# A change to a kernel

A Trainium2 kernel in raw Bass. Each change is traced through the code before it is run; then its result is given, and at the end why.

## The inputs

From the reference program:

~~~python
D_MODEL = 1024
BATCH = 1
SEQ = 512
DEPTH = 1
PLE_DIM = 256
ATTN_HEADS = 8
ATTN_HEAD_DIM = 64
ATTN_WIDTH = ATTN_HEADS * ATTN_HEAD_DIM
Q_BLOCK = 128
CONV_WIDTH = ATTN_WIDTH
CONV_K = 3
N_BRANCH = 2
PEER_HEADS = 8
PEER_NKEYS = 128
PEER_N_EXPERTS = PEER_NKEYS * PEER_NKEYS
PEER_QDIM = 256
PEER_HALF = PEER_QDIM // 2
PEER_TOPK = 16
TOKEN_CHUNK = 128
EPS = 1e-6
IN_SIZES = [ATTN_WIDTH, ATTN_WIDTH, ATTN_WIDTH, ATTN_HEADS,
            CONV_WIDTH, CONV_WIDTH, CONV_WIDTH, D_MODEL, D_MODEL]
IN_TOTAL = sum(IN_SIZES)
IN_SPLITS = np.cumsum(IN_SIZES)[:-1].tolist()
kernel_name = "fox_shortconv_peer_hybrid"
_drawn_inputs = setup_inputs
def setup_inputs(seed: int = 0) -> dict:
    key = jax.random.key(seed)
    ks = jax.random.split(key, 20)
    D = D_MODEL
    f32 = jnp.float32
    nrm = lambda k, shape, s: jax.random.normal(k, shape, f32) * s
    return {
        "x": nrm(ks[0], (BATCH, SEQ, D), 1.0),
        "p": nrm(ks[1], (DEPTH, BATCH, SEQ, PLE_DIM), 1.0),
        "g_mix": 1.0 + nrm(ks[2], (DEPTH, D), 0.02),
        "w_in": nrm(ks[3], (DEPTH, D, IN_TOTAL), D ** -0.5),
        "b_f": jax.random.uniform(ks[4], (DEPTH, ATTN_HEADS), f32, 1.0, 6.0),
        "conv_w": nrm(ks[5], (DEPTH, CONV_K, CONV_WIDTH), CONV_K ** -0.5),
        "w_branch": nrm(ks[6], (DEPTH, N_BRANCH, ATTN_WIDTH, D), ATTN_WIDTH ** -0.5),
        "w_out": nrm(ks[7], (DEPTH, D, D), D ** -0.5),
        "g_ffn": 1.0 + nrm(ks[8], (DEPTH, D), 0.02),
        "w_peer_q": nrm(ks[9], (DEPTH, D, PEER_HEADS, PEER_QDIM), D ** -0.5),
        "peer_k1": nrm(ks[10], (DEPTH, PEER_HEADS, PEER_NKEYS, PEER_HALF), PEER_HALF ** -0.5),
        "peer_k2": nrm(ks[11], (DEPTH, PEER_HEADS, PEER_NKEYS, PEER_HALF), PEER_HALF ** -0.5),
        "peer_u": nrm(ks[12], (DEPTH, PEER_N_EXPERTS, D), D ** -0.5),
        "peer_v": nrm(ks[13], (DEPTH, PEER_N_EXPERTS, D), PEER_HEADS ** -0.5),
        "g_ple": 1.0 + nrm(ks[14], (DEPTH, D), 0.02),
        "w_ple_gate": nrm(ks[15], (DEPTH, D, D), D ** -0.5),
        "w_ple_proj": nrm(ks[16], (DEPTH, PLE_DIM, D), PLE_DIM ** -0.5),
        "g_final": 1.0 + nrm(ks[17], (D,), 0.02),
    }
def setup_inputs(seed=0):
    import zlib
    import numpy as np
    out = dict(_drawn_inputs(seed))
    spreads = {}
    factors = {'g_ple': 42.925, 'g_final': 8.249}
    for name, (base, spread) in spreads.items():
        noise = np.random.default_rng([zlib.crc32(name.encode()), seed]).standard_normal(out[name].shape)
        drawn = base * np.exp(spread * noise) if base else spread * noise
        out[name] = __import__('jax').numpy.asarray(drawn.astype(out[name].dtype))
    for name, factor in factors.items():
        out[name] = (out[name] * factor).astype(out[name].dtype)
    return out
~~~

## The kernel

This version passes the check below. Parts that the changes do not touch are left out, as marked.

~~~python
from contextlib import ExitStack
import concourse.bass as bass
from concourse import mybir
F32 = mybir.dt.float32
F32R = mybir.dt.float32r
BF16 = mybir.dt.bfloat16
U32 = mybir.dt.uint32
ALU = mybir.AluOpType
ACT = mybir.ActivationFunctionType
AX = mybir.AxisListType
P = 128
T = 512
TT = T // P
D = 1024
DC = D // P
HEADS = 8
PAIRS = HEADS // 2
HD = 64
# ... lines 19 to 21 left out
PH = 8
NK = 128
TOPK = 16
HK = PH * TOPK
EPS = 1e-6
MASKED = -3.0e38
UW = 1024
# ... lines 29 to 34 left out
U_PQ = U_OUT + DC
N_PQ = 2 * PH
PLAIN_PQ = 3
U_DENSE = U_PQ + N_PQ
# ... lines 39 to 44 left out
LEAD = 4
# ... lines 46 to 49 left out
LAST = 4
RING = 8
TILE_ORDER = (1, 2, 3, 0)
BATCH = 16
# ... lines 54 to 56 left out
U_V0 = U_DENSE + NK
U_PLE = U_DENSE + 2 * NK
U_GATE = U_PLE + 3
N_UNITS = U_GATE + DC
END_ORDER = (1, 2, 0, 3)
RAW = 4
SL = 8
STEPS = [(half, i, 0, T) for half in range(2) for i in range(TT)]
STEPS[-1:] = [(1, TT - 1, 0, T // 2), (1, TT - 1, T // 2, T)]
# ... lines 66 to 70 left out
def pair_share(pair, s):
    start, n = sum(PAIR_CHUNKS[:pair]), PAIR_CHUNKS[pair]
    ahead = AHEAD if pair == 0 else 0
    def before(s):
        return start if s == 0 else start + ahead + (n - ahead) * s // (2 * TT)
    return range(before(s), before(s + 1))
GT = 32
CH = T // GT
ZERO = 1024
ZEROS = NK * DENSE // ZERO
# ... lines 81 to 89 stand in the diff
    return [k for k in range(HK) if BATCH // 2 + k * 7 // 8 == step]
def batch_at(step):
    return [b for b in range(BATCHES) if BATCH // 2 + 3 + BATCH * 7 // 8 * b == step]
def low_by_dve(n):
# ... lines 94 to 103 stand in the diff
A11, A12, A22, S1, S2, S3, S4 = range(7)
T1, T2, T3, T4 = range(4)
def paired(n):
    return U_DENSE + PAIR_U <= n < U_DENSE + PAIR_END
def pair_of(n):
    return (n - U_DENSE - PAIR_U) // 2
def highs_before(n):
    return sum(not paired(k) for k in range(n))
def kept_before(u):
    return sum(not paired(U_DENSE + k) for k in range(u))
def peer_block_kernel(nc, xT, pT, stream, w_f, b_f, conv_w, gains, keysT, gate_dram, gelu_dram, outT):
    ctx = ExitStack()
    with ctx:
        def sb(name, shape, dt, where=ctx):
            return where.enter_context(nc.sbuf_tensor(name, shape, dt))
        score_dram = nc.dram_tensor("score_dram", (NK, P, T), F32, kind="Internal").ap()
        gates = nc.dram_tensor("gates", (P, NK, DENSE), F32, kind="Internal").ap()
        def sem(name):
            return ctx.enter_context(nc.semaphore(name))
# ... lines 123 to 126 left out
        tokens.close()
        rows = sb("rows", [P, ROWS, D], F32)
        raw = sb("raw", [P, RAW, UW], F32)
        wh = sb("wh", [P, SL, UW], F32R)
# ... lines 131 to 144 stand in the diff
        attn_h = sb("attn_h", [P, CC, T], F32R, mix)
        attn_l = sb("attn_l", [P, CC, T], F32R, mix)
        conv_h = sb("conv_h", [P, CC, T], F32R, mix)
# ... lines 148 to 185 left out
        pick_w = sb("pick_w", [P, HK], F32)
        ssq2 = sb("ssq2", [P, TT], F32)
        std2 = sb("std2", [P, TT], F32)
# ... lines 189 to 196 stand in the diff
        zeros = sb("zeros", [P, ZERO], F32, rt)
        keys = sb("keys", [P, N_PQ, NK], F32, rt)
        qT = gout[:, 2:4, :]
# ... lines 200 to 206 stand in the diff
        plain.close()
        rs = ExitStack()
        cand = sb("cand", [P, PH, TOPK, TOPK], F32, rs)
        i12b = sb("i12b", [P, N_PQ, TOPK], BF16, rs)
        top = sb("top", [P, PH, TOPK], F32, rs)
        topj = sb("topj", [P, PH, TOPK], U32, rs)
# ... lines 213 to 219 left out
        rt.close()
# ... lines 221 to 231 left out
        sparse_sum = sb("sparse_sum", [P, D], F32, ex)
# ... lines 233 to 239 left out
        squares = sb("squares", [P, D], F32, pl)
# ... lines 241 to 244 left out
        pairs = [ctx.enter_context(nc.psum_tensor(f"pair{b}", [P, D], F32)) for b in range(4)]
        psum = [pairs[b // 2][:, b % 2 * T:(b % 2 + 1) * T] for b in range(8)]
# ... lines 247 to 253 left out
        unit_used = sem("unit_used")
        consts = sem("consts")
# ... lines 256 to 259 left out
        std_ready = sem("std_ready")
# ... lines 261 to 295 left out
        sc_out = sem("sc_out")
# ... lines 297 to 307 left out
        th_done = sem("th_done")
        tl_done = sem("tl_done")
        sums_ready = sem("sums_ready")
# ... lines 311 to 316 stand in the diff
        picks_in = [sem(f"picks_in{i}") for i in range(BATCHES)]
        rows_in = [sem(f"rows_in{i}") for i in range(ROWS)]
        pick_ready = sem("pick_ready")
# ... lines 320 to 341 left out
        std3_ready = sem("std3_ready")
# ... lines 343 to 353 left out
        wsplit = sem("wsplit")
# ... lines 355 to 367 left out
        def wait_low(eng, n):
            if paired(n):
                eng.wait_ge(pair_lo, 4 * pair_of(n) + 2)
            elif low_by_dve(n):
                eng.wait_ge(low_own, lows_before(n + 1, True))
            else:
                eng.wait_ge(lo_done, lows_before(n + 1, False))
        @block.sync
        def _(sp):
            def load_x(i):
                sp.dma_start(x[:, 2 * i:2 * i + 2, :], xT[2 * i:2 * i + 2].rearrange("c p t -> p c t")).then_inc(x_in[i], 16)
            def load_block(b):
                if b >= IN_BUFS:
                    sp.wait_ge(w_done, b - IN_BUFS + 1)
                elif b == 0:
                    sp.wait_ge(unit_used, U_DENSE + PAIR_END)
# ... lines 384 to 393 left out
            for n in range(N_UNITS):
                m = n - U_V0
# ... lines 396 to 406 left out
                elif U_PLE < n < U_GATE:
                    sp.dma_start(raw[:, n % RAW, :], stream[U_PLE + 5 * (n - U_PLE - 1)]).then_inc(raw_in[n % RAW], 16)
                elif n >= U_GATE:
                    half, kk = divmod(n - U_GATE, 4)
                    first = U_PLE + 5 * half + 1
                    part = stream[first:first + 4, :, 2 * P * kk:2 * P * (kk + 1)]
                    sp.dma_start(raw[:, n % RAW, :].rearrange("p (j w) -> p j w", j=4),
                                 part.rearrange("j p w -> p j w")).then_inc(raw_in[n % RAW], 16)
# ... lines 415 to 422 left out
            for i in range(4):
                sp.wait_ge(stored[i], 32)
        @block.gpsimd
# ... lines 426 to 432 stand in the diff
            pool.wait_ge(consts, 6)
            nc.gpsimd.affine_select(out=ident[:], in_=ident[:], compare_op=ALU.not_equal, fill=1.0, base=0,
                                    pattern=[[-1, P]], channel_multiplier=1).then_inc(consts2, 1)
            nc.gpsimd.affine_select(out=tri[:], in_=tri[:], compare_op=ALU.is_ge, fill=0.0, base=0,
                                    pattern=[[1, T]], channel_multiplier=-1).then_inc(consts2, 1)
            nc.gpsimd.affine_select(out=mask[:], in_=mask[:], compare_op=ALU.is_ge, fill=MASKED, base=0,
                                    pattern=[[-1, P]], channel_multiplier=1).then_inc(consts2, 1)
            nc.gpsimd.iota(iota_nk[:], pattern=[[1, NK]], base=0, channel_multiplier=0,
# ... lines 441 to 447 stand in the diff
                    return
                pool.wait_ge(hi_done, n + 1)
# ... lines 450 to 455 stand in the diff
                    pool.wait_ge(zero_out, 16 * ZEROS)
                if i % TOPK == 0:
                    pool.wait_ge(gates_ready, PH * r + h + 1)
# ... lines 459 to 465 stand in the diff
            for n in range(U_PQ + SL - 1):
                low(n)
            pool.wait_ge(unit_used, U_PQ)
            nc.gpsimd.memset(zeros[:], 0.0).then_inc(zero_set, 1)
            for n in range(U_PQ + SL - 1, U_DENSE + SL):
                low(n)
            for u in range(POOL_U):
                low(U_DENSE + u + SL)
# ... lines 474 to 486 left out
            pool.wait_ge(unit_used, U_V0)
            for i in range(4):
                pool.wait_ge(score_kept[i], 16 * (NK // 4))
            for step in range(NK):
                if step >= 1:
                    pool.wait_ge(unit_used, U_V0 + step)
# ... lines 493 to 497 left out
        def _(pe):
# ... lines 499 to 502 left out
            def w(part, n, c):
                return part[:, n % SL, c * P:(c + 1) * P]
            def project(n, bank, c0=0, c1=DC):
# ... lines 506 to 509 left out
                if c1 == DC:
                    last.then_inc(unit_used, 1)
                return last
            def project_pair(n, bank, chunks_ready, before):
                wait_low(pe, n + 1)
                for c in range(DC):
                    pe.wait_ge(chunks_ready, before + c + 1)
                    for k in range(2):
                        last = three(psum[bank + k][:], w(wh, n + k, c), w(wl, n + k, c), hh[:, c, :], hl[:, c, :],
                                     c == 0, c == DC - 1)
                        if c == DC - 1:
                            last.then_inc(unit_used, 1)
# ... lines 522 to 532 left out
            def values(j, part, weights, first, last_part):
                for c in (2 * j, 2 * j + 1):
                    if part is hl:
                        pe.wait_ge(xl_ready, c + 1)
                    elif first:
# ... lines 538 to 544 left out
            for j in range(4):
# ... lines 546 to 553 left out
                values(j, hh, wl, False, True).then_inc(unit_used, 1)
# ... lines 555 to 623 left out
            for dc in range(DC):
# ... lines 625 to 639 left out
                last.then_inc(unit_used, 1)
# ... lines 641 to 646 left out
            def plain_query(n, c0, c1):
# ... lines 648 to 652 left out
                if c1 == DC:
                    last.then_inc(unit_used, 1)
            def score(n):
# ... lines 656 to 658 left out
                if n >= 2:
                    pe.wait_ge(sc_out, n - 1)
# ... lines 661 to 665 left out
            for n in range(N_PQ):
# ... lines 667 to 683 left out
            score(N_PQ - 1)
            def score_chunk(u, c, which):
                if c == 0 and which == 0:
                    if u < 2:
                        pe.wait_ge(pq_out, N_PQ)
                    elif u >= PAIR_END and u < PAIR_END + 2:
                        pe.wait_ge(part_added, 4 * (PAIR_N - 2 + u - PAIR_END) + 1)
                    else:
                        pe.wait_ge(early_done, kept_before(u - 1))
                    wait_low(pe, U_DENSE + u)
                weights, halves = ((wh, hh), (wh, hl), (wl, hh))[which]
                last = nc.tensor.matmul(psum[u % 2][:], w(weights, U_DENSE + u, c), halves[:, c, :],
# ... lines 696 to 706 stand in the diff
            def quarter(p, block, bank, bh, bl, start, stop):
                for c in range(KHALF):
                    at = 4 * (p % 2) * UW + (block * KHALF + c) * P
                    ah, al = wh_flat[:, at:at + P], wl_flat[:, at:at + P]
# ... lines 711 to 714 left out
            def tokens(k, j):
                at = (slice(None), slice(k * KHALF, (k + 1) * KHALF), slice(j * THALF, (j + 1) * THALF))
                return hh[at], hl[at]
            def product(p, block, bank, half, bh, bl):
                return quarter(p, block, psum[bank + p % 2][:, half * THALF:(half + 1) * THALF], bh, bl, True, True)
            def pair_products(p):
                pe.wait_ge(pair_lo, 4 * p + 1)
                if p < 2:
                    pe.wait_ge(early_done, kept_before(PAIR_U - 1 + p))
                else:
                    pe.wait_ge(part_kept, p - 1)
                product(p, A11, 6, 0, *tokens(0, 0)).then_inc(made, 1)
                if p >= 2:
                    pe.wait_ge(part_added, 4 * (p - 1))
                product(p, A12, 0, 0, *tokens(1, 0)).then_inc(made, 1)
                pe.wait_ge(pair_lo, 4 * p + 2)
                product(p, A22, 4, 1, th[:, T4], tl[:, T4]).then_inc(made, 1)
                pe.wait_ge(pair_lo, 4 * p + 3)
                product(p, S1, 2, 0, th[:, T1], tl[:, T1]).then_inc(made, 1)
                product(p, S2, 0, 1, th[:, T2], tl[:, T2]).then_inc(made, 1)
                pe.wait_ge(pair_lo, 4 * p + 4)
                product(p, S3, 2, 1, th[:, T3], tl[:, T3]).then_inc(made, 1)
                product(p, S4, 4, 0, *tokens(1, 1)).then_inc(unit_used, 2)
            for u in range(PAIR_U):
# ... lines 739 to 744 stand in the diff
                pair_products(p)
            for u in range(PAIR_END, NK):
                for c in range(DC):
                    for which in range(3):
                        score_chunk(u, c, which)
                if u == NK - TAIL_U + 1:
                    pe.wait_ge(part_added, 4 * PAIR_N)
                    turn_x(0, 2).then_inc(x_turned, 1)
                    turn_x(1, 1)
                elif u == NK - TAIL_U + 5:
                    pe.wait_ge(sum_copied, 1)
                    turn_x(2, 2)
            def block_values(b, tile):
                at = slice((tile - 1) * P, tile * P)
                for half in range(2):
                    cols = slice(half * T, (half + 1) * T)
# ... lines 761 to 773 stand in the diff
                for c in range(DC):
                    if c == 4 and right is not None:
                        pe.wait_ge(right3, right)
# ... lines 777 to 779 left out
            def turn2(i):
# ... lines 781 to 783 left out
                elif i == 0:
                    pe.wait_ge(wsplit, NK)
                turn(normed[i % 2], i % 2, turned2)
            for tile in range(1, TT):
                for b in range(NK - LAST, NK):
                    if tile == 1:
                        wait_low(pe, U_V0 + b)
                        pe.wait_ge(wsplit, b + 1)
                    last = block_values(b, tile)
                    if tile == TT - 1:
                        last.then_inc(unit_used, 1)
                    elif b == NK - 1:
# ... lines 796 to 801 left out
            def weights(part, n, parts, k, order):
                return part[:, n % SL, :].rearrange(order, j=4, k=parts)[:, k]
            def embedding(half, tile):
# ... lines 805 to 808 left out
                for k in range(2):
                    at = slice(k * T + tile * P, k * T + (tile + 1) * P)
                    n = U_PLE + 1 + half
                    last = three(bank, wh[:, U_PLE % SL, at], wl[:, U_PLE % SL, at],
# ... lines 813 to 823 left out
            def ple_gate(step):
                half, i, first, end = STEPS[step]
# ... lines 826 to 846 left out
            for step in range(len(STEPS)):
# ... lines 848 to 854 left out
        def _(act):
# ... lines 856 to 861 left out
            def next_high(n):
                if n + SL < N_UNITS:
                    act.wait_ge(unit_used, n + 1)
                    high(n + SL)
            def square(k, c):
                if c >= 2:
                    act.wait_ge(sq_used, DC * k + c - 1)
# ... lines 869 to 882 stand in the diff
                plain_high(0, hh, 2 * i)
                plain_high(0, hh, 2 * i + 1)
                if i == 0:
# ... lines 886 to 898 left out
            for c in range(DC):
                if c == 6:
                    act.wait_ge(unit_used, U_V + 4)
                    for tt in range(TT):
                        last = nc.scalar.activation(v_sb[:, tt, :], psum[tt][:], ACT.Copy, scale=factor[:, tt:tt + 1])
                    last.then_inc(v_out, 1)
                elif c % 2 == 0:
                    act.wait_ge(unit_used, U_V + c // 2 + 1)
# ... lines 907 to 915 left out
            nc.scalar.activation(fe[:], fa[:], ACT.Exp, scale=-1.0).then_inc(f_exp, 1)
            act.wait_ge(f_exp, 1)
            nc.scalar.activation(fa[:], fe[:], ACT.Ln, bias=ones[:, 0:1]).then_inc(f_ln, 1)
# ... lines 919 to 927 left out
            def mix_out(m):
                act.wait_ge(unit_used, U_MIX + m + 1)
# ... lines 930 to 937 left out
                scale = HD ** -0.5 if kind == "q" else 1.0
# ... lines 939 to 942 left out
                for e in range(2):
                    r = slice(HD * e, HD * (e + 1))
                    last = nc.scalar.activation(dst[r, pair % 2, e, :], psum[m % 3][r, :], ACT.Copy, scale=scale)
# ... lines 946 to 958 left out
            for pair in range(PAIRS):
                for s in range(2 * TT):
# ... lines 961 to 975 left out
                    nc.scalar.activation(probs[g % 3][:, 0:(qi + 1) * P], psum[3 + g % 2][:, 0:(qi + 1) * P], ACT.Exp,
                                         bias=nmax[:, g % 3:g % 3 + 1],
# ... lines 978 to 980 left out
            for dc in range(DC):
                b = 4 * (dc % 2)
                for k, buf in enumerate((sig_a, sig_c)):
                    act.wait_ge(unit_used, U_MERGE + 3 * dc + k + 1)
                    if dc >= 2:
                        act.wait_ge(mg_out, dc - 1)
                    elif dc == 0:
                        act.wait_ge(pv_done, 2 * TT * PAIRS)
                        act.wait_ge(mix_dve, by_dve(len(MIX)))
                    nc.scalar.activation(buf[:, dc % 2, :], psum[b + k][:], ACT.Sigmoid).then_inc(sig_done, 1)
# ... lines 991 to 993 left out
            for c in range(DC):
                if c == 0:
                    act.wait_ge(unit_used, U_OUT - 1)
                elif c == DC - 1:
                    next_high(U_OUT - 1)
# ... lines 999 to 1005 stand in the diff
                plain_high(1, xh, c)
                if c < DC - 1:
                    next_high(U_OUT + c)
            root(1)
            def score_out(n):
# ... lines 1011 to 1013 left out
                if n < PLAIN_PQ:
                    for tt in range(TT):
                        last = nc.scalar.activation(scores[:, n % 2, tt, :], psum[2 + n % 2][:, tt * NK:(tt + 1) * NK], ACT.Copy,
                                                    scale=factor[:, tt:tt + 1])
                    last.then_inc(sc_out, 1)
                    return
                nc.scalar.activation(scores[:, n % 2], psum[2 + n % 2][:].rearrange("p (t n) -> p t n", t=TT),
                                     ACT.Copy).then_inc(sc_out, 1)
            def query_out(n):
                act.wait_ge(unit_used, U_PQ + n + 1)
# ... lines 1024 to 1027 left out
            for c in range(DC):
# ... lines 1029 to 1031 left out
                elif c == 5:
# ... lines 1033 to 1036 left out
            for n in range(2, N_PQ):
# ... lines 1038 to 1040 left out
            score_out(N_PQ - 1)
            def scores_out(u):
                act.wait_ge(unit_used, U_DENSE + u + 1)
# ... lines 1044 to 1046 left out
                if u < PAIR_U - SL or u >= PAIR_END:
                    next_high(U_DENSE + u)
# ... lines 1049 to 1053 left out
            def pair_high(p, k):
                n = U_DENSE + PAIR_U + 2 * p
                base = 4 * (p % 2) * UW
                if k == 0:
                    act.wait_ge(unit_used, n - 4 if p == 0 else n - 2)
                    act.wait_ge(raw_in[n % RAW], 16 * (n // RAW + 1))
                    part, block = raw[:, n % RAW, :], A11
                elif k == 1:
                    act.wait_ge(raw_in[(n + 1) % RAW], 16 * ((n + 1) // RAW + 1))
                    part, block = raw[:, (n + 1) % RAW, KHALF * P:], A22
                else:
                    act.wait_ge(sums_ready, 2 * p + k - 1)
                    part, block = sums[:, 2 * (k - 2):2 * (k - 1), :].rearrange("p s w -> p (s w)"), S1 if k == 2 else S3
                at = base + block * KHALF * P
                width = KHALF * P if k == 1 else 2 * KHALF * P
                nc.scalar.activation(wh_flat[:, at:at + width], part, ACT.Copy).then_inc(pair_hi, 1)
            def copy_first(p):
                act.wait_ge(made, 6 * p + 1)
# ... lines 1072 to 1078 left out
            def high_of_next(p, k):
                if p + 1 < PAIR_N:
                    pair_high(p + 1, k)
                else:
                    act.wait_ge(unit_used, U_DENSE + PAIR_END - 2)
                    high(U_DENSE + PAIR_END + k)
            def pair_steps(p):
# ... lines 1086 to 1092 left out
                if p == PAIR_N - 1:
                    act.wait_ge(unit_used, U_DENSE + PAIR_END)
                    high(U_DENSE + PAIR_END + 4)
                    high(U_DENSE + PAIR_END + 5)
                    keep_pair(p)
                    high(U_DENSE + PAIR_END + 6)
                    high(U_DENSE + PAIR_END + 7)
            def token_quarter(k):
                act.wait_ge(t_ready, k + 1)
                which = (T1, T2, T4, T3)[k]
                nc.scalar.activation(th[:, which].rearrange("p c t -> p (c t)"), sums[:, 0:2, :].rearrange("p s w -> p (s w)"),
                                     ACT.Copy).then_inc(th_done, 1)
            def act_bank(b):
                return psum[6 + b % 2 if b < LEAD else b % 2][:, 0:DENSE]
            def gelu(b):
# ... lines 1108 to 1110 left out
                if b == LEAD:
                    act.wait_ge(early_done, kept_before(NK))
                elif 2 <= b < LEAD or b > LEAD + 1:
                    act.wait_ge(wsplit, b - 1)
                nc.scalar.activation(act_bank(b), score_in[:, b % IN_BUFS, :], ACT.Gelu).then_inc(gelu_done, 1)
            def high_act(b):
# ... lines 1117 to 1119 left out
                if b >= RING:
                    act.wait_ge(unit_used, U_V0 + b - RING + 1)
                nc.scalar.activation(act_h[:, b % RING, :], act_bank(b), ACT.Copy).then_inc(wcopy, 1)
            for u in range(NK):
                for r in range(TT):
                    if EXP_AT[r] == u:
                        act.wait_ge(top_ready, r + 1)
                        nc.scalar.activation(top[:], top[:], ACT.Exp).then_inc(gexp, 1)
                if not paired(U_DENSE + u):
                    scores_out(u)
                elif u % 2 == 0:
                    pair_steps(pair_of(U_DENSE + u))
                if T_AT <= u < T_AT + 4:
                    token_quarter(u - T_AT)
                if u == PAIR_U - 5:
                    pair_high(0, 0)
                    pair_high(0, 1)
                elif u == PAIR_U - 4:
# ... lines 1138 to 1143 left out
                if step >= -LEAD:
                    high_act(step + LEAD)
                if -LEAD - 2 <= step < -2:
                    gelu(step + LEAD + 2)
            gelu(LEAD)
            gelu(LEAD + 1)
            for step in range(NK):
                high_act(step + LEAD)
                gelu(step + LEAD + 2)
                for batch in batch_at(step):
                    act.wait_ge(picks_in[batch], 16 * BATCH)
                    part = slice(BATCH * batch, BATCH * (batch + 1))
                    nc.scalar.activation(picked[:, part], picked[:, part], ACT.Gelu).then_inc(pick_gelu, 1)
                if step < NK - SL:
                    next_high(U_V0 + step)
            def std_of(tile):
                if tile == 0:
                    act.wait_ge(row_added, HK)
                else:
                    act.wait_ge(x_copied, tile)
# ... lines 1164 to 1170 stand in the diff
                for half in range(2):
                    act.wait_ge(hf2_ready, 2 * i + half + 1)
                    nc.scalar.activation(hh[:, 4 * half:4 * (half + 1), cols],
# ... lines 1174 to 1180 left out
            for n in range(U_PLE - SL, U_PLE - LAST):
# ... lines 1182 to 1191 left out
            for n in range(U_PLE - LAST, U_PLE):
                next_high(n)
                if n < U_PLE - 1:
                    embeddings(1, [n - U_PLE + LAST + 1])
# ... lines 1196 to 1198 left out
                high(n + SL)
            def std3_of(i):
                act.wait_ge(squared3, TT + i + 1)
# ... lines 1202 to 1218 stand in the diff
                    act.wait_ge(bias_ready, 1)
                    std3_of(0)
                    std3_of(1)
                elif step == TT + 2:
# ... lines 1223 to 1229 stand in the diff
        @block.vector
        def _(dve):
            chain = [0]
# ... lines 1233 to 1245 left out
            def norm(k):
                dve.wait_ge(std_ready, k + 1)
                link(nc.vector.reciprocal(factor[:], factor[:]))
                for tt in range(TT):
                    nc.vector.tensor_scalar(rstd[:, tt * P:(tt + 1) * P], ident[:], factor[:, tt:tt + 1], None,
# ... lines 1251 to 1300 left out
            def mix_out(m):
                kind, pair = MIX[m], (m - 2) // 5
                dve.wait_ge(unit_used, U_MIX + m + 1)
# ... lines 1304 to 1347 left out
            for dc in range(DC):
# ... lines 1349 to 1352 left out
                dve.wait_ge(unit_used, U_MERGE + 3 * dc + 3)
# ... lines 1354 to 1358 left out
            for dc in range(DC):
                dve.wait_ge(unit_used, U_OUT + dc + 1)
# ... lines 1361 to 1394 left out
            for n in range(N_PQ):
                dve.wait_ge(sc_out, n + 1)
                best([(scores[:, n % 2, tt, :], v12[:, tt, n, :], i12[:, tt, n, :]) for tt in range(TT)])
                dve.wait_ge(dve_own, chain[0])
                nc.vector.memset(gsum[:, 0, 0:1], 0.0).then_inc(sc_used, 1)
            for r, tt in enumerate(TILE_ORDER):
# ... lines 1401 to 1437 left out
                if tt == 0:
                    link(nc.vector.scalar_tensor_tensor(out=picked[:], in0=first, scalar=float(NK), in1=second, op0=ALU.mult, op1=ALU.add))
                    nc.vector.tensor_scalar(row_at[:], picked[:], float(NK * U_V0), None, ALU.add).then_inc(pick_ready, 1)
                    nc.vector.tensor_scalar(score_at[:], picked[:], float(T), token[:, 0:1], ALU.mult, ALU.add).then_inc(pick_ready, 1)
# ... lines 1442 to 1466 left out
            def low_act(b):
# ... lines 1468 to 1470 left out
                nc.vector.tensor_tensor(act_l[:, b % RING, :], act_bank(b), act_h[:, b % RING, :].bitcast(F32),
                                        ALU.subtract).then_inc(wsplit, 1)
# ... lines 1473 to 1500 left out
            def token_low(k):
                dve.wait_ge(th_done, k + 1)
                dve.wait_ge(t_ready, k + 1)
                which = (T1, T2, T4, T3)[k]
                nc.vector.tensor_tensor(tl[:, which], quarter_a, th[:, which].bitcast(F32), ALU.subtract).then_inc(tl_done, 1)
# ... lines 1506 to 1537 left out
            def pair_low(p, k):
                n, half = U_DENSE + PAIR_U + 2 * p, KHALF * P
                dve.wait_ge(pair_hi, 4 * p + k + 1)
                if k == 0:
                    part, block = raw[:, n % RAW, :], A11
                elif k == 1:
                    part, block = raw[:, (n + 1) % RAW, half:], A22
                else:
                    dve.wait_ge(sums_ready, 2 * p + k - 1)
                    part, block = sums[:, 2 * (k - 2):2 * (k - 1), :].rearrange("p s w -> p (s w)"), S1 if k == 2 else S3
                at = 4 * (p % 2) * UW + block * half
# ... lines 1549 to 1551 left out
            def add_parts(p):
# ... lines 1553 to 1557 left out
                dve.wait_ge(made, 6 * p + 5)
# ... lines 1559 to 1561 left out
                dve.wait_ge(made, 6 * p + 6)
# ... lines 1563 to 1566 left out
                dve.wait_ge(unit_used, U_DENSE + u + 2)
# ... lines 1568 to 1600 left out
            for step in range(NK):
                weigh(step + LEAD + 1)
                low_act(step + LEAD)
                for batch in batch_at(step):
                    dve.wait_ge(pick_gelu, batch + 1)
                    part = slice(BATCH * batch, BATCH * (batch + 1))
                    nc.vector.tensor_tensor(pick_w[:, part], picked[:, part], pick_g[:, part], ALU.mult).then_inc(pick_weight, 1)
# ... lines 1608 to 1612 left out
            def copy_x(tile):
                if tile == TT - 1:
                    dve.wait_ge(unit_used, U_PLE)
# ... lines 1616 to 1618 left out
            def scale2(i):
# ... lines 1620 to 1624 left out
                nc.vector.tensor_scalar(normed[i % 2], xt[tile], std2[:, tile:tile + 1], None, ALU.mult).then_inc(normed2, 1)
# ... lines 1626 to 1663 left out
            def scale3(i):
                dve.wait_ge(std3_ready, i + 1)
                nc.vector.reciprocal(std3[:, i:i + 1], std3[:, i:i + 1]).then_inc(rstd3_ready, 1)
                dve.wait_ge(rstd3_ready, i + 1)
                part = xt[END_ORDER[i]][:, 0:T] if i == TT - 1 else xt[END_ORDER[i]]
                nc.vector.tensor_scalar(part, part, std3[:, i:i + 1], None, ALU.mult).then_inc(left3, 1)
# ... lines 1670 to 1677 left out
            for step, (half, i, first, end) in enumerate(STEPS):
# ... lines 1679 to 1686 left out
                part = xt[tile][:, half * T + first:half * T + end]
                nc.vector.tensor_tensor(part, part, change, ALU.add).then_inc(x3_ready, 1)
                if step == TT - 1:
                    dve.wait_ge(squared3, TT)
                    nc.vector.tensor_scalar(bias3[:], ssq3[:, 0, :], 1.0 / D, EPS, ALU.mult, ALU.add).then_inc(bias_ready, 1)
# ... lines 1692 to 1698 left out
                elif step == TT + 3:
                    dve.wait_ge(squared3, step + 1)
                    nc.vector.scalar_tensor_tensor(out=bias3[:, i:i + 1], in0=ssq3[:, 1, i:i + 1], scalar=1.0 / D,
                                                   in1=bias3[:, i:i + 1], op0=ALU.mult, op1=ALU.add).then_inc(bias_ready, 1)
# ... lines 1703 to 1706 left out
def weight_stream(np, w_in, w_branch, w_out, w_peer_q, peer_u, peer_v, w_ple_gate, w_ple_proj):
# ... lines 1708 to 1713 left out
    at = dict.fromkeys(parts, 0)
# ... lines 1715 to 1734 left out
    for half in range(2):
# ... lines 1736 to 1763 left out
~~~

## The check

Each version is built for the chip and then run in the instruction-level simulator with its race detector on. The run must end, and the outputs must be finite and agree with the reference within bounds. A version can fail by a data race, a semaphore race, a deadlock, NaN or inf, wrong values, a read of memory that it has not written, or a refusal by the build. The simulator fills memory that was never written with NaN and refuses most reads of bytes that still belong to an earlier tile. The race detector takes semaphore waits and drains, with what follows from them, as order. Queue order serves between TensorE's matmuls and transposes, except in the row-tile case below; on another engine it does not order a compute instruction's write after an earlier compute instruction's read, whatever the distance. It also counts as data races, when nothing orders them, two engines on one PSUM bank and 32-partition quadrant, reads included; two matmuls from different row tiles of one tiling mode into one bank and quadrant; and two Pool instructions in which different Q7 cores both read or both write the same 16 partitions, the cores being counted from each operand's start partition. A wait on an engine's compute instruction covers its earlier compute instructions. Most reads of SBUF or PSUM bytes last written under another tensor's name are refused, padding included.

## Change 1, to the kernel above

~~~diff
--- before.py
+++ after.py
@@ -81,9 +81,7 @@
 HEAD_ORDER = [(0, 0), (0, 1), (0, 2), (0, 3), (1, 0), (0, 4), (1, 1), (0, 5), (1, 2), (0, 6)]
 HEAD_ORDER += [(2, 0), (1, 3), (0, 7), (2, 1), (1, 4), (2, 2), (1, 5), (2, 3), (1, 6), (2, 4), (1, 7), (2, 5), (2, 6), (2, 7)]
 def pace(i):
-    if i < 65:
-        return 6 + i * 4 // 13
-    return 26 + (i - 65) * 2 // 7 if i < 198 else 64 + (i - 198) * 4 // 13
+    return 4 * PACED_U + i * 8 // 7 if i < 196 else 4 * PAIR_U + (i - 196) * 13 // 12
 def picks_at(step):
     return [k for k in range(HK) if (k // 2 if k < BATCH else BATCH // 2 + (k - BATCH) * 7 // 8) == step]
 def rows_at(step):
@@ -94,10 +92,11 @@
     return n >= U_DENSE + POOL_U + SL
 def lows_before(n, by_dve):
     return sum(low_by_dve(k) == by_dve and not paired(k) for k in range(n))
-EXP_AT = (3, 19, 35, 51)
+EXP_AT = (5, 19, 35, 51)
 PAIR_U = 64
 PAIR_N = 28
 PAIR_END = PAIR_U + 2 * PAIR_N
+PACED_U = 8
 THALF = T // 2
 KHALF = DC // 2
 T_AT = 54
@@ -131,14 +130,15 @@
         wl = sb("wl", [P, SL, UW], F32R)
         ones = sb("ones", [P, P], F32)
         mean_w = sb("mean_w", [P, 1], F32)
-        eps = sb("eps", [P, 1], F32)
+        small = sb("small", [P, 1 + TT], F32)
+        eps = small[:, 0:1]
+        token = small[:, 1:]
         factor = sb("factor", [P, TT], F32)
         ident = sb("ident", [P, P], F32)
         iota_nk = sb("iota_nk", [P, NK], F32)
         iota_k = sb("iota_k", [P, TOPK], BF16)
         gain = sb("gain", [P, 4, DC], F32)
         rstd = sb("rstd", [P, T], F32)
-        token = sb("token", [P, P // 4], F32)
         mix = ExitStack()
         sq = sb("sq", [P, 2, T], F32, mix)
         hf = sb("hf", [P, 2, T], F32, mix)
@@ -189,8 +189,8 @@
         ssq3 = sb("ssq3", [P, 2, TT], F32)
         bias3 = sb("bias3", [P, TT], F32)
         std3 = sb("std3", [P, TT], F32)
-        last_sum = sb("last_sum", [P, 1], F32)
-        spare = sb("spare", [P, 2 * TT + 2], F32)
+        spare = sb("spare", [P, 2 * TT + 3], F32)
+        last_sum = spare[:, 2 * TT + 2:]
         gate_at = sb("gate_at", [P, TT - 1, HK], U32)
         gate_val = sb("gate_val", [P, TT - 1, HK], F32)
         rt = ExitStack()
@@ -200,7 +200,7 @@
         scores = sb("scores", [P, 2, TT, NK], F32, rt)
         v12 = sb("v12", [P, TT, N_PQ, TOPK], F32, rt)
         i12 = sb("i12", [P, TT, N_PQ, TOPK], U32, rt)
-        gsum = sb("gsum", [P, 4, PH], F32, rt)
+        gsum = sb("gsum", [P, 8, PH], F32, rt)
         plain = ExitStack()
         xh = sb("xh", [P, DC, T], F32R, plain)
         xl = sb("xl", [P, DC, T], F32R, plain)
@@ -311,6 +311,7 @@
         pair_hi = sem("pair_hi")
         pair_lo = sem("pair_lo")
         made = sem("made")
+        quarter_done = sem("quarter_done")
         part_kept = sem("part_kept")
         part_added = sem("part_added")
         low_own = sem("low_own")
@@ -426,7 +427,7 @@
         def _(pool):
             nc.gpsimd.memset(mean_w[:], 1.0 / D).then_inc(consts, 1)
             nc.gpsimd.memset(ones[:], 1.0).then_inc(consts, 1)
-            nc.gpsimd.memset(eps[:], EPS).then_inc(consts, 1)
+            nc.gpsimd.memset(eps, EPS).then_inc(consts, 1)
             nc.gpsimd.memset(ident[:], 0.0).then_inc(consts, 1)
             nc.gpsimd.memset(tri[:], 1.0).then_inc(consts, 1)
             nc.gpsimd.memset(mask[:], 0.0).then_inc(consts, 1)
@@ -441,7 +442,7 @@
                            allow_small_or_imprecise_dtypes=True).then_inc(consts2, 1)
             nc.gpsimd.iota(iota_k[:], pattern=[[1, TOPK]], base=0, channel_multiplier=0,
                            allow_small_or_imprecise_dtypes=True).then_inc(consts2, 1)
-            nc.gpsimd.iota(token[:, 0:TT], pattern=[[P, TT]], base=0, channel_multiplier=1,
+            nc.gpsimd.iota(token, pattern=[[P, TT]], base=0, channel_multiplier=1,
                            allow_small_or_imprecise_dtypes=True).then_inc(consts2, 1)
             def low(n):
                 if low_by_dve(n):
@@ -450,6 +451,23 @@
                 nc.gpsimd.tensor_tensor(wl[:, n % SL, :], raw[:, n % RAW, :], wh[:, n % SL, :].bitcast(F32),
                                         ALU.subtract).then_inc(lo_done, 1)
             gate_list = gates.rearrange("b a t -> (b a t)").unsqueeze(1)
+            def wait_step(at):
+                if 4 * PAIR_U <= at < 4 * PAIR_U + 7 * PAIR_N:
+                    p, part = divmod(at - 4 * PAIR_U, 7)
+                    if part:
+                        pool.wait_ge(made, 6 * p + part)
+                    else:
+                        pool.wait_ge(unit_used, U_DENSE + PAIR_U + 2 * p)
+                    return
+                u, part = divmod(at, 4)
+                before = u - PACED_U
+                if u >= PAIR_U:
+                    u, part = divmod(at - 4 * PAIR_U - 7 * PAIR_N, 4)
+                    u, before = u + PAIR_END, PAIR_U - PACED_U + u
+                if part:
+                    pool.wait_ge(quarter_done, 3 * before + part)
+                else:
+                    pool.wait_ge(unit_used, U_DENSE + u)
             def scatter(i):
                 r, h = HEAD_ORDER[i // TOPK]
                 if i == 0:
@@ -459,7 +477,7 @@
                     if h > 0:
                         pool.wait_ge(scattered[r], 16 * TOPK * h)
                 if i == 0 or pace(i) > pace(i - 1):
-                    pool.wait_ge(unit_used, U_DENSE + pace(i))
+                    wait_step(pace(i))
                 k = TOPK * h + i % TOPK
                 nc.gpsimd.indirect_dma_start(gate_list, bass.IndirectOffsetOnAxis(ap=gate_at[:, r, k:k + 1], axis=0),
                                              gate_val[:, r, k:k + 1], None).then_inc(scattered[r], 16)
@@ -696,11 +714,12 @@
                                         start=c == 0 and which == 0, stop=c == DC - 1 and which == 2)
                 if c == DC - 1 and which == 2:
                     last.then_inc(unit_used, 1)
-            pe.wait_ge(sc_out, N_PQ)
+                elif c % 2 == 1 and which == 2 and (PACED_U <= u < PAIR_U or u >= PAIR_END):
+                    last.then_inc(quarter_done, 1)
             def turn_x(tile, pair):
                 for c in range(DC):
                     last = nc.tensor.matmul(pairs[pair][:, c * P:(c + 1) * P], x[:, c, tile * P:(tile + 1) * P], ident[:],
-                                            start=c % 4 == 0, stop=tile == 0 and c % 4 == 3)
+                                            start=c % 4 == 0, stop=tile == 0 and c % 4 == 3, is_transpose=True)
                 return last
             wh_flat = wh[:].rearrange("p s w -> p (s w)")
             wl_flat = wl[:].rearrange("p s w -> p (s w)")
@@ -739,6 +758,7 @@
                 for c in range(DC):
                     for which in range(3):
                         score_chunk(u, c, which)
+            pe.wait_ge(sc_out, N_PQ)
             pe.wait_ge(th_done, 4)
             pe.wait_ge(tl_done, 4)
             for p in range(PAIR_N):
@@ -761,13 +781,19 @@
                     last = three(pairs[tile][:, cols], act_h[:, b % RING, at], act_l[:, b % RING, at],
                                  wh[:, (U_V0 + b) % SL, cols], wl[:, (U_V0 + b) % SL, cols], False, b == NK - 1)
                 return last
-            for b in range(NK - LAST):
+            for b in range(2):
+                wait_low(pe, U_V0 + b)
+                pe.wait_ge(wsplit, b + 1)
+                for tile in range(1, TT - 1):
+                    block_values(b, tile)
+            pe.wait_ge(wsplit, LEAD)
+            turn_x(TT - 1, TT - 1)
+            for b in range(2):
+                block_values(b, TT - 1).then_inc(unit_used, 1)
+            for b in range(2, NK - LAST):
                 wait_low(pe, U_V0 + b)
                 pe.wait_ge(wsplit, b + 1)
                 for tile in range(1, TT):
-                    if b == 0 and tile == TT - 1:
-                        pe.wait_ge(wsplit, LEAD)
-                        turn_x(tile, tile)
                     last = block_values(b, tile)
                 last.then_inc(unit_used, 1)
             def turn(rows, pair, done, right=None):
@@ -869,14 +895,14 @@
                 nc.scalar.activation(psum[4 + c % 2], x[:, c, :], ACT.Square).then_inc(sq_ready, 1)
             def root(k):
                 act.wait_ge(sum_ready, k + 1)
-                nc.scalar.activation(factor[:], psum[6][:, 0:TT], ACT.Sqrt, bias=eps[:]).then_inc(std_ready, 1)
+                nc.scalar.activation(factor[:], psum[6][:, 0:TT], ACT.Sqrt, bias=eps).then_inc(std_ready, 1)
             def normed_high(k, c):
                 act.wait_ge(hf_ready, DC * k + c + 1)
                 nc.scalar.activation(hh[:, c, :], psum[4 + c % 2], ACT.Copy).then_inc(hh_ready, 1)
             def plain_high(k, high_part, c):
                 nc.scalar.activation(high_part[:, c, :], x[:, c, :], ACT.Copy, scale=gain[:, k, c:c + 1]).then_inc(xh_ready, 1)
             act.wait_ge(consts, 6)
-            nc.scalar.activation(spare[:, 0:1], eps[:], ACT.Sqrt)
+            nc.scalar.activation(spare[:, 0:1], eps, ACT.Sqrt)
             act.wait_ge(gain_in, 16)
             for i in range(2):
                 act.wait_ge(x_in[i], 16)
@@ -999,7 +1025,7 @@
                 act.wait_ge(mg_out, c + 1)
                 nc.scalar.activation(hh[:, c, :], merged[:, c, :], ACT.Copy).then_inc(mh_ready, 1)
             act.dma_start(keys[:], keysT).then_inc(keys_in, 16)
-            nc.scalar.activation(spare[:, 0:1], eps[:], ACT.Sqrt)
+            nc.scalar.activation(spare[:, 0:1], eps, ACT.Sqrt)
             for c in range(DC):
                 act.wait_ge(wo_out, c + 1)
                 square(1, c)
@@ -1164,7 +1190,7 @@
                     act.wait_ge(squared2, tile)
                 nc.scalar.activation(squares[:], xt[tile], ACT.Square, accum_out=ssq2[:, tile:tile + 1]).then_inc(squared2, 1)
                 act.wait_ge(squared2, tile + 1)
-                nc.scalar.activation(std2[:, tile:tile + 1], ssq2[:, tile:tile + 1], ACT.Sqrt, bias=eps[:],
+                nc.scalar.activation(std2[:, tile:tile + 1], ssq2[:, tile:tile + 1], ACT.Sqrt, bias=eps,
                                      scale=1.0 / D).then_inc(std2_ready, 1)
             def high2(i):
                 cols = slice(END_ORDER[i] * P, (END_ORDER[i] + 1) * P)
@@ -1202,17 +1228,17 @@
                 nc.scalar.activation(std3[:, i:i + 1], ssq3[:, 1, i:i + 1], ACT.Sqrt, bias=bias3[:, i:i + 1],
                                      scale=1.0 / D).then_inc(std3_ready, 1)
             for step, (half, i, first, end) in enumerate(STEPS):
-                nc.scalar.activation(spare[:, step:step + 1], eps[:], ACT.Sigmoid)
+                nc.scalar.activation(spare[:, step:step + 1], eps, ACT.Sigmoid)
                 act.wait_ge(gate_ready, step + 1)
                 if step >= 2:
                     act.wait_ge(upd_ready, step - 1)
                 nc.scalar.activation(sg[:, step % 2, 0:end - first], psum[6 + step % 2][:, 0:end - first], ACT.Sigmoid).then_inc(sg_ready, 1)
                 if step == len(STEPS) - 1:
-                    nc.scalar.activation(spare[:, step + 1:step + 2], eps[:], ACT.Sqrt)
+                    nc.scalar.activation(spare[:, step + 1:step + 2], eps, ACT.Sqrt)
                 act.wait_ge(x3_ready, step + 1)
                 if step >= 1:
                     act.wait_ge(squared3, step)
-                total = ssq3[:, half, i:i + 1] if step < len(STEPS) - 1 else last_sum[:]
+                total = ssq3[:, half, i:i + 1] if step < len(STEPS) - 1 else last_sum
                 nc.scalar.activation(squares[:, 0:end - first], xt[END_ORDER[i]][:, half * T + first:half * T + end], ACT.Square,
                                      accum_out=total).then_inc(squared3, 1)
                 if step == TT + 1:
@@ -1223,7 +1249,7 @@
                     std3_of(i)
             act.wait_ge(squared3, len(STEPS))
             act.wait_ge(bias_ready, 2)
-            nc.scalar.activation(std3[:, TT - 1:TT], last_sum[:], ACT.Sqrt, bias=bias3[:, TT - 1:TT], scale=1.0 / D).then_inc(std3_ready, 1)
+            nc.scalar.activation(std3[:, TT - 1:TT], last_sum, ACT.Sqrt, bias=bias3[:, TT - 1:TT], scale=1.0 / D).then_inc(std3_ready, 1)
             act.wait_ge(rstd3_ready, TT)
             right = xt[END_ORDER[TT - 1]][:, T:D]
             nc.scalar.activation(right, right, ACT.Copy, scale=std3[:, TT - 1:TT]).then_inc(right3, 1)
~~~

### Trace

1. The hunks in order.
 - `pace` now returns steps counted from `4 * PACED_U` and `4 * PAIR_U`.
 - `EXP_AT[0]` goes from 3 to 5; `PACED_U = 8` is new.
 - `small` [P,5] replaces `eps` and `token`; `eps` is column 0 and `token` columns 1 to 4.
 - `spare` grows to 11 columns; `last_sum` is column 10.
 - `gsum` becomes [P,8,PH].
 - Semaphore `quarter_done` is added.
 - The `eps` memset and `token` iota use the slices.
 - `wait_step` replaces the scatter's wait on `unit_used`.
 - `score_chunk` increments `quarter_done`; `pe.wait_ge(sc_out, N_PQ)` moves behind the first 64 dense units.
 - `turn_x` gets `is_transpose=True`.
 - The value loop is split: blocks 0 and 1 do tiles 1 and 2, then `turn_x(3, 3)`, then tile 3.
 - ScalarE lines take `eps` and `last_sum` without `[:]`.

2. The pacing range. `HEAD_ORDER` holds 10 + 14 = 24 heads, so i runs 0 to 383. i = 0 gives 32. i = 195 gives 32 + 222 = 254, below 256. i = 196 gives 256. i = 383 gives 256 + 187*13//12 = 458. The function is monotone, so `pace(i) > pace(i - 1)` still detects each step.

3. `wait_step` by hand. at = 32: `divmod(32, 4)` = (8, 0), so the wait is `unit_used >= U_DENSE + 8`. at = 33: part 1, before = 0, wait `quarter_done >= 1`. at = 254: u = 63, part 2, before = 55, wait for 167. at = 256: p = 0, part 0, wait for `unit_used` at U_DENSE + 64. at = 451: p = 27, part 6, wait `made >= 168`. The pair range ends before 256 + 196 = 452. at = 458: `divmod(6, 4)` = (1, 2). The tuple assignment evaluates its right side with the old u, so u = 121 and before = 56 + 1 = 57; the wait is for 173.

4. Are those counts produced? `score_chunk` increments at c = 1, 3, 5 with which = 2, since c = 7 takes the `unit_used` branch. That is 3 per unit. Units 8 to 63 give 168; units 120 to 127 give 24 more. 173 is reached at c = 3 of unit 121, exactly the intended place. `pair_products` increments `made` for A11, A12, A22, S1, S2 and S3, six per pair, 28*6 = 168. Only TensorE increments these semaphores, and its matmuls complete in program order, so no wait can be met by a different increment.

5. Can the longer pacing deadlock? Pool's last scatter formerly waited for unit 120 (64 + 185*4//13 = 120); it now waits until the middle of unit 121. Unit 121 needs its low part, which `low_by_dve` gives to VectorE once n reaches U_DENSE + POOL_U + SL. `POOL_U` is in left-out lines. The Pool lows it does own stand before the scatter loop as far as printed. The sync queue's block-0 load already waits for `U_DENSE + PAIR_END`; where it sits against the raw loads of units 120 and 121 is left out. ScalarE writes the highs of `U_DENSE + PAIR_END + k` in the last `pair_steps`, from raw units waited for there, so nothing printed makes unit 121 depend on the finished scatters.

6. Does the slower start of scatter leave its data guards? `gates_ready`, `zero_out` and `scattered[r]` waits remain in `scatter`. Only the pace wait changed, and it protects no bytes of its own.

7. `EXP_AT[0] = 5`. ScalarE now does `scores_out(3)` and `scores_out(4)` before taking `top_ready >= 1`. VectorE, waiting on that exponential, must not be needed for units 3 and 4. Their lows are Pool's, because 5 < POOL_U + 8, and ScalarE supplies the highs. The `top` buffer is still handed over by `top_ready` and `gexp`.

8. `small`. Pool memsets column 0 (`consts`) and iota fills columns 1 to 4 (`consts2`), disjoint bytes, both starting at partition 0 so the same Q7 core owns the same partitions. ScalarE's first `eps` read follows `act.wait_ge(consts, 6)`. `token[:, 0:1]` slices an access pattern, as `psum[...]` entries already are. Four tokens columns suffice for TT = 4.

9. `spare`. `STEPS` has 7 + 2 = 9 entries, so the scratch writes reach column `step + 1` = 9. `last_sum` is column 10: disjoint. It is read after `act.wait_ge(squared3, len(STEPS))`, and under the same tensor name that wrote it.

10. Space and overlays. `token` frees 128 bytes and `gsum` takes 128 more; `eps` and `last_sum` change by a few bytes. Later `plain` tensors move by about a hundred bytes against `mix` tensors. Whether a boundary now crosses a live neighbour depends on left-out declarations; it remains a residual risk. No printed read uses the new `gsum` rows.

11. The moved `sc_out` wait. It protects banks 2 and 3, which `score_out` reads through `psum[2 + n % 2]`. `score_chunk` writes `psum[u % 2]`, banks 0 and 1, behind `pq_out >= N_PQ` for u < 2 and `early_done` for the other units below 64. Banks 2 and 3 are next written by S1 in `pair_products`, after the wait's new place.

12. `is_transpose=True`. The call is matmul(out, x chunk, ident), matching the Trainium skill's page "TensorE: Matmul & The Clock Gate", out = in.T @ identity. x feeds fp32 `ident` and lands in fp32 `pairs`, so dtypes agree. Would the later `False`-start accumulation lose x? The skill's PSUM page says that an fp32 transpose does set the written bits; only 1- or 2-byte outputs may not. Start at c = 0 and c = 4 clears each of the two banks once; the other chunks hit clear bits and overwrite. Accumulation of values then adds onto x.

13. The split value loop. `turn_x(3, 3)` writes banks 6 and 7, used by `act_bank(b)` for b < 4. It still follows `wsplit >= LEAD`. Block 1 on tiles 1 and 2 writes banks 2 to 5, already turned at units 120 and 124. Is something needed by block 1 gated on `unit_used` U_V0 + 1? Its weight slot was freed by unit U_V0 - 7, and `act_h` slot 1 is first use. ScalarE's `high_act(b)` waits for use only for b >= 8, so wsplit reaches 4 independently.

14. Increments. Tile 3 of block 0 gives U_V0 + 1 after all its three tiles, and block 1 gives U_V0 + 2. `range(2, NK - LAST)` continues with no gap; slots are released only after their last reader.

15. Weighing. No printed line fails. The riskiest change is the fp32 transpose as accumulation seed, closed by `start=c % 4 == 0` with fp32 operands setting the bits; next is the moved `sc_out` wait, closed by its place before `pair_products`. Left-out overlays and the load position keep some doubt. The forecast is a pass.

Verdict before the run: it passes the check (chance of passing: 80 in 100).

### Result

The version passed the check.

## Why change 1 passed

A near version read memory that it had not written, or went out of bounds:

~~~text
RuntimeError: Attempt to read data for sbuf tensor token (id: 63) accessed memory that's potentially conflicting with
  - attn_h (line 117, 
~~~

From that version to this one (the hunks that bear on the fault; 7 others are left out):

~~~diff
--- before.py
+++ after.py
@@ -131,5 +131,7 @@
         ones = sb("ones", [P, P], F32)
         mean_w = sb("mean_w", [P, 1], F32)
-        eps = sb("eps", [P, 1], F32)
+        small = sb("small", [P, 1 + TT], F32)
+        eps = small[:, 0:1]
+        token = small[:, 1:]
         factor = sb("factor", [P, TT], F32)
         ident = sb("ident", [P, P], F32)
@@ -190,5 +192,4 @@
         spare = sb("spare", [P, 2 * TT + 3], F32)
         last_sum = spare[:, 2 * TT + 2:]
-        token = sb("token", [P, TT], F32)
         gate_at = sb("gate_at", [P, TT - 1, HK], U32)
         gate_val = sb("gate_val", [P, TT - 1, HK], F32)
@@ -442,5 +443,5 @@
             nc.gpsimd.iota(iota_k[:], pattern=[[1, TOPK]], base=0, channel_multiplier=0,
                            allow_small_or_imprecise_dtypes=True).then_inc(consts2, 1)
-            nc.gpsimd.iota(token[:], pattern=[[P, TT]], base=0, channel_multiplier=1,
+            nc.gpsimd.iota(token, pattern=[[P, TT]], base=0, channel_multiplier=1,
                            allow_small_or_imprecise_dtypes=True).then_inc(consts2, 1)
             def low(n):
~~~

The fragile spot is the lifetime of `token`. Pool's iota fills it at the start of the kernel, and the printed read comes much later, in routing: `nc.vector.tensor_scalar(score_at[:], picked[:], float(T), token[:, 0:1], ALU.mult, ALU.add)`. In between, the mixer tensors are live, `attn_h` among them.

The line that keeps this right is `small = sb("small", [P, 1 + TT], F32)`, declared before `mix = ExitStack()` in the default `ctx`. With `token = small[:, 1:]`, the 16 bytes per partition lie in a tensor placed before any `mix` tensor and held throughout.

The near version wrote `token = sb("token", [P, TT], F32)` after `spare` and `last_sum`, behind the `mix` declarations. Its message names `token` conflicting with `attn_h`, so the late tensor reused bytes that `attn_h` wrote after the early iota. The close of `mix` is left out, and the message is cut before the reader. The deciding rule is the check's: most reads of SBUF or PSUM bytes last written under another tensor's name are refused, the read of `token` here among them.

`spare` stands in the same late region and is also written early, but that write is scratch and no printed line reads it back. `last_sum` is written at the last of the `STEPS` and read after `squared3`. Chip behaviour of either version: not run.

The trace in hindsight. The forecast was right. Its numbers recount: 254 and 458 from `pace`, waits 167, 168 and 173, nine `STEPS`, 128 bytes each for the old `token` and the `gsum` growth.

The reasons are incomplete on the real risk. Step 8 checks who writes `small` and that its columns are disjoint, but never follows `token` from the early iota past `attn_h` to the routing read. Step 10 left overlays as "a residual risk"; the pass settles that for the simulator.

Left-out lines carry step 5 on where scatters and raw loads stand, step 6 in "it protects no bytes of its own", and step 13 in "units 120 and 124", since `TAIL_U` is not printed. The pass shows no deadlock or race there.

To carry over. When a change moves or merges a small constant written at the kernel's start, check that its declaration stands before the scoped tensors whose bytes are reused, and follow it from that write to its last read.
